# A change to a kernel

A Trainium2 kernel in Tile for eight cores. Each change is traced through the code before it is run; then its result is given, and at the end why.

## The inputs

From the reference program:

~~~python
D_MODEL = 1024
BATCH = 1
SEQ = 256
DEPTH = 2
ATT_HEADS = 8
ATT_KV_HEADS = 2
HEAD_DIM = 64
WINDOW = 128
ATT_BLOCK = 128
ATT_WIDTH = ATT_HEADS * HEAD_DIM
KV_WIDTH = ATT_KV_HEADS * HEAD_DIM
CONV_WIDTH = 512
CONV_K = 3
POOL_SIZES = (2, 4, 8, 16)
POOL_GROUP = 128
POOL_WIDTH = 512
SGU_GROUPS = 4
SGU_CHUNK = 128
SGU_WIDTH = 512
SGU_GROUP = SGU_WIDTH // SGU_GROUPS
N_BRANCH = 4
BRANCH_WIDTH = 512
IN_COLS = ATT_WIDTH + 2 * KV_WIDTH + 3 * CONV_WIDTH + POOL_WIDTH + 2 * SGU_WIDTH + N_BRANCH * D_MODEL
FFN_HIDDEN = 2816
N_EXPERTS = 8
TOP_K = 2
N_DENSE = (DEPTH + 1) // 2
N_MOE = DEPTH // 2
RMS_EPS = 1e-6
NEG_INF = -1e30
kernel_name = "hybrid_gated_multimixer_moe_trunk"
_drawn_inputs = setup_float32
def setup_float32(seed: int = 0) -> dict:
    key = jax.random.key(0)
    ks = jax.random.split(key, 24)
    nrm = lambda k, shape, scale: jax.random.normal(k, shape, jnp.float32) * scale
    gain = lambda k, shape: 1.0 + 0.05 * jax.random.normal(k, shape, jnp.float32)
    return {
        "x": nrm(ks[0], (BATCH, SEQ, D_MODEL), 1.0),
        "ln_mix_g": gain(ks[1], (DEPTH, D_MODEL)),
        "w_in": nrm(ks[2], (DEPTH, D_MODEL, IN_COLS), D_MODEL ** -0.5),
        "attn_sinks": nrm(ks[3], (DEPTH, ATT_HEADS), 1.0),
        "conv_w": nrm(ks[4], (DEPTH, CONV_K, CONV_WIDTH), CONV_K ** -0.5),
        "pool_w": nrm(ks[5], (DEPTH, len(POOL_SIZES), POOL_GROUP, POOL_GROUP), POOL_GROUP ** -0.5),
        "pool_scale": gain(ks[6], (DEPTH, POOL_WIDTH)),
        "sgu_w": nrm(ks[7], (DEPTH, SGU_GROUPS, SGU_CHUNK, SGU_CHUNK), SGU_CHUNK ** -0.5),
        "sgu_b": gain(ks[8], (DEPTH, SGU_GROUPS, SGU_CHUNK)),
        "w_branch": nrm(ks[9], (DEPTH, N_BRANCH, BRANCH_WIDTH, D_MODEL), BRANCH_WIDTH ** -0.5),
        "w_out": nrm(ks[10], (DEPTH, D_MODEL, D_MODEL), D_MODEL ** -0.5),
        "ln_ffn_g": gain(ks[11], (DEPTH, D_MODEL)),
        "dense_w_gate": nrm(ks[12], (N_DENSE, D_MODEL, FFN_HIDDEN), D_MODEL ** -0.5),
        "dense_w_up": nrm(ks[13], (N_DENSE, D_MODEL, FFN_HIDDEN), D_MODEL ** -0.5),
        "dense_w_down": nrm(ks[14], (N_DENSE, FFN_HIDDEN, D_MODEL), FFN_HIDDEN ** -0.5),
        "router_w": nrm(ks[15], (N_MOE, D_MODEL, N_EXPERTS), D_MODEL ** -0.5),
        "router_b": nrm(ks[16], (N_MOE, N_EXPERTS), 0.01),
        "moe_w_gate": nrm(ks[17], (N_MOE, N_EXPERTS, D_MODEL, FFN_HIDDEN), D_MODEL ** -0.5),
        "moe_w_up": nrm(ks[18], (N_MOE, N_EXPERTS, D_MODEL, FFN_HIDDEN), D_MODEL ** -0.5),
        "moe_w_down": nrm(ks[19], (N_MOE, N_EXPERTS, FFN_HIDDEN, D_MODEL), FFN_HIDDEN ** -0.5),
        "ln_final_g": gain(ks[20], (D_MODEL,)),
    }
def setup_float32(seed=0):
    import zlib
    import numpy as np
    out = dict(_drawn_inputs(seed))
    spreads = {}
    factors = {'attn_sinks': 2.871, 'router_b': 6.418}
    for name, (base, spread) in spreads.items():
        noise = np.random.default_rng([zlib.crc32(name.encode()), seed]).standard_normal(out[name].shape)
        drawn = base * np.exp(spread * noise) if base else spread * noise
        out[name] = __import__('jax').numpy.asarray(drawn.astype(out[name].dtype))
    for name, factor in factors.items():
        out[name] = (out[name] * factor).astype(out[name].dtype)
    return out
def setup_inputs():
    return {k: jnp.asarray(v).astype(jnp.bfloat16) for k, v in setup_float32(0).items()}
~~~

## The kernel

This version passes the check below. Parts that the changes do not touch are left out, as marked.

~~~python
import ml_dtypes
import numpy as np
import concourse.bass as bass
from concourse import mybir
F32 = mybir.dt.float32
BF = mybir.dt.bfloat16
F32R = mybir.dt.float32r
ALU = mybir.AluOpType
ACTF = mybir.ActivationFunctionType
AX = mybir.AxisListType
D = 1024
S = 256
IN_COLS = 7936
COL_Q, COL_K, COL_V, COL_C, COL_P, COL_U, COL_SV, COL_G = 0, 512, 640, 768, 2304, 2816, 3328, 3840
FH = 352
EH = 2816
NHT = 22
CAP = 96
EPS = 1e-6
ALL = ("core_a", "core_b", "hbm")
PAIR = ("core_a", "core_b")
def input_shard_spec():
    return {
        "attn_sinks": (None, ALL),
        "conv_w": (None, None, ALL),
        "pool_w": (None, PAIR, None, "hbm"),
        "pool_scale": (None, ALL),
        "sgu_w": (None, PAIR, None, None),
        "sgu_b": (None, PAIR, None),
        "w_branch": (None, "hbm", None, PAIR),
        "w_out": (None, None, ALL),
        "ln_ffn_g": (None, ALL),
        "dense_w_gate": (None, None, ALL),
        "dense_w_up": (None, None, ALL),
        "dense_w_down": (None, ALL, None),
        "moe_w_gate": (None, ALL, None, None),
        "moe_w_up": (None, ALL, None, None),
        "moe_w_down": (None, ALL, None, None),
    }
def _tables():
    p = np.arange(128)[:, None]
    f = np.arange(128)[None, :]
    ident = (p == f).astype(np.float32)
    neg = -1e30
    m_prev = np.where(f > p, 0.0, neg)
    m_cur = np.where(f <= p, 0.0, neg)
    tab = np.concatenate([ident, m_cur, m_prev], axis=1)
    bands = []
    t = np.arange(256)[None, :]
    s = np.arange(256)[:, None]
    for w in (2, 4, 8, 16):
        cnt = np.minimum(t + 1, w)
        m = ((s <= t) & (s > t - w)) / cnt - (s == t)
        bands.append(np.concatenate([m[:128, :128], m[:128, 128:], m[128:, 128:]], axis=1))
    bands = np.concatenate(bands, axis=1)
    sel = np.concatenate([np.broadcast_to(np.eye(8)[e][None, :], (128, 8)) for e in range(8)], axis=1)
    return (tab.astype(ml_dtypes.bfloat16), bands.astype(ml_dtypes.bfloat16),
            np.ascontiguousarray(sel, dtype=np.float32))
def kernel(tc, ins, outs):
    nc = tc.nc
    out = outs[0]
    pe, dve, act, pool_e, sp = nc.tensor, nc.vector, nc.scalar, nc.gpsimd, nc.sync
    pid = sp.partition_id()
    tab_np, bands_np, sel_np = _tables()
    tab_d = nc.inline_tensor(tab_np, name="tab_c")
    bands_d = nc.inline_tensor(bands_np, name="bands_c")
    sel_d = nc.inline_tensor(sel_np, name="sel_c")
    import contextlib
    es = contextlib.ExitStack()
    ET = mybir.EngineType
    with es:
        cst = es.enter_context(tc.sbuf_pool(name="cst", bufs=1))
        exch = es.enter_context(tc.sbuf_pool(name="exch", bufs=1))
        wts = es.enter_context(tc.sbuf_pool(name="wts", bufs=1))
        wk = es.enter_context(tc.sbuf_pool(name="wk", bufs=1))
        wk2 = es.enter_context(tc.sbuf_pool(name="wk2", bufs=2))
        ps = es.enter_context(tc.psum_pool(name="ps", bufs=1))
        cnt = [0]
        def T(pool, shape, dt=BF, name=None, tag=None, **kw):
            cnt[0] += 1
            nm = f"{name}_{cnt[0]}"
            return pool.tile(shape, dt, name=nm, tag=tag or nm, **kw)
        def mm(dt=F32, shape=None):
            return T(ps, shape or [128, 512], dt, name="mm", tag="mm", bufs=4)
        def sm(dt=F32, shape=None):
            return T(ps, shape or [128, 512], dt, name="sm", tag="sm", bufs=2)
        r_br = T(exch, [128, 8, 256], name="r_br")
        r_mg = T(exch, [128, 2, 8, 256], name="r_mg")
        r_x = T(exch, [128, 8, 256], name="r_x")
        r_st = T(exch, [128, 9, 2], F32, name="r_st")
        r_sf = T(exch, [128, 2, 9, 1], F32, name="r_sf")
        r_a2a = T(exch, [128, 8, 256], name="r_a2a")
        r_y = r_mg[:].rearrange("p i r f -> p (i r f)")[:, 0:1024].rearrange("p (r f) -> p r f", r=8)
        r_f = r_br[:].rearrange("p s t -> p (s t)").rearrange("p (b r d) -> p b r d", b=2, r=8)
        AG = dict(repeat="R p f -> S p R f")
        A2A = dict(rearrange="R p S f -> S p R f")
        NSEM = 24
        cc = es.enter_context(tc.collective(replica_groups=[list(range(8))],
                                            shared_outs=[r_br[:], r_mg[:], r_x[:], r_st[:], r_sf[:], r_a2a[:]], sems=NSEM))
        nsem = [0]
        es.enter_context(tc.manual_schedule(engines={ET.PE, ET.DVE, ET.Activation, ET.Pool, ET.SP}))
        def send(dst, src, kind):
            sem = cc.sems[nsem[0]]
            nsem[0] += 1
            n = cc.remote_dma_broadcast_einops(dst, src, remote_sem=sem, **kind)
            return sem, n, dst
        def land(tok):
            cc.wait_inc(tok[0], tok[1], acquire=[tok[2]])
        SYNC = mybir.DependencyInfo(mybir.DependencyClass.Sync, mybir.DependencyReason.DATA)
        def load(out_, in_, gate=None):
            i = sp.dma_start(out=out_, in_=in_)
            if gate is not None:
                tc.add_manual_dep(i.ins, gate.ins.name, SYNC, reason="load order")
        def mul(out_, a, b):
            return dve.tensor_tensor(out=out_, in0=a, in1=b, op=ALU.mult)
        XT = 45056 + 19 * 4096
        xin = T(wts, [128, 2, D], name="xin", offset=XT + 4096)
        load(xin[:, 0], ins["x"][0, 0:128])
        tab = T(cst, [128, 768], name="tab")
        ident, amask, upper, strict = tab[:, 0:128], tab[:, 128:512], tab[:, 512:640], tab[:, 640:768]
        act.dma_start(out=ident, in_=tab_d[:, 0:128])
        gmix = T(cst, [8, 128], name="gmix")
        act.dma_start(out=gmix[:], in_=ins["ln_mix_g"][0].rearrange("(k p) -> k p", p=128))
        load(xin[:, 1], ins["x"][0, 128:256])
        act.dma_start(out=tab[:, 128:384], in_=tab_d[:, 128:384])
        ones = T(cst, [128, 128], name="ones")
        dve.memset(ones[:], 1.0)
        onesf = T(cst, [128, 128], F32R, name="onesf")
        dve.memset(onesf[:].bitcast(F32), 1.0)
        identf = T(cst, [128, 128], F32, name="identf")
        mhalf = T(cst, [128, 2], F32, name="mhalf")
        pool_e.memset(mhalf[:], -0.5)
        pool_e.memset(r_st[:, 8], D * EPS)
        pool_e.memset(r_sf[:, :, 8], D * EPS)
        zpad = T(cst, [128, 258], name="zpad")
        pool_e.memset(zpad[:], 0.0)
        W_FFN = 24 * 1024 + 512
        WGU = 22 * 2048
        class MixW:
            pass
        def proj_tiles(w):
            w.w1 = T(wts, [128, 8, 384], name="w1", offset=0)
            w.w2 = T(wts, [128, 8, 256], name="w2", offset=6144)
        def rest_tiles(w):
            w.w3 = T(wts, [128, 8, 2, 256], name="w3", offset=10240)
            w.wb = T(wts, [128, 8, 256], name="wb", offset=18432)
            w.wo = T(wts, [128, 8, 128], name="wo", offset=22528)
        queue = []
        def put(total, emit, piece=2):
            queue.append([total, 0, emit, piece])
        def feed(n, gate=None):
            while n > 0 and queue:
                q = queue[0]
                m = min(max(n, 1), q[0] - q[1], q[3]) if q[3] else q[0]
                q[2](q[1], q[1] + m, gate)
                q[1] += m
                n -= m
                if q[1] == q[0]:
                    queue.pop(0)
        def load_proj(w, l):
            src = ins["w_in"][l].rearrange("(k p) c -> p k c", p=128)
            def cols(dst, off, n):
                put(2 * n // 64, lambda a, b, gate: load(dst, src[:, :, bass.ds(off, n)], gate), 0)
            cols(w.w1[:, :, 0:64], pid * 64 + COL_Q, 64)
            cols(w.w1[:, :, 64:128], pid * 64 + COL_C, 64)
            cols(w.w1[:, :, 128:192], (pid // 4) * 64 + COL_K, 64)
            cols(w.w1[:, :, 192:256], pid * 64 + (COL_C + 512), 64)
            cols(w.w1[:, :, 320:384], pid * 64 + (COL_C + 1024), 64)
            cols(w.w1[:, :, 256:320], pid * 64 + COL_U, 64)
            cols(w.w2[:, :, 0:64], (pid // 4) * 64 + COL_V, 64)
            cols(w.w2[:, :, 64:192], (pid // 2) * 128 + COL_P, 128)
            cols(w.w2[:, :, 192:256], pid * 64 + COL_SV, 64)
        def load_rest(w, l):
            src = ins["w_in"][l].rearrange("(k p) c -> p k c", p=128)
            for j in range(2):
                put(4, lambda a, b, g, j=j: load(
                    w.w3[:, 2 * a:2 * b, j, :],
                    src[:, 2 * a:2 * b, bass.ds((pid % 2) * 2048 + (pid // 2) * 256 + (COL_G + j * 1024), 256)], g), 4)
            for j in range(2):
                put(2, lambda a, b, g, j=j: load(w.wb[64 * j:64 * j + 64],
                                                 ins["w_branch"][l, j].rearrange("(r p) c -> p r c", p=64), g), 0)
            put(2, lambda a, b, g: load(w.wo[:].rearrange("p (q i) c -> p q (i c)", i=2),
                                        ins["w_out"][l].rearrange("(q p i) c -> p q (i c)", q=4, i=2), g), 0)
        mw0 = MixW()
        proj_tiles(mw0)
        rest_tiles(mw0)
        load_proj(mw0, 0)
        feed(8)
        snk = T(cst, [128, 2], name="snk")
        sp.dma_start(out=snk[:], in_=ins["attn_sinks"].rearrange("l h -> h l").broadcast_to([128, 2]),
                     allow_slow_non_contiguous=True)
        feed(4)
        convw = T(cst, [128, 2, 3], name="convw")
        sp.dma_start(out=convw[64:128], in_=ins["conv_w"].rearrange("l j c -> c l j"),
                     allow_slow_non_contiguous=True)
        feed(8)
        bands = T(cst, [128, 384], name="bands")
        sp.dma_start(out=bands[:], in_=bands_d[:, bass.ds((pid // 2) * 384, 384)])
        sgw = T(cst, [128, 2, 128], name="sgw")
        sp.dma_start(out=sgw[:], in_=ins["sgu_w"].rearrange("l g t s -> t (l g) s"))
        sgb = T(cst, [1, 2, 128], name="sgb")
        sp.dma_start(out=sgb[:], in_=ins["sgu_b"].rearrange("l g t -> g l t"))
        plw = T(cst, [128, 2, 64], name="plw")
        sp.dma_start(out=plw[:], in_=ins["pool_w"].rearrange("l g c d -> c (l g) d"))
        pls = T(cst, [64, 2], name="pls")
        sp.dma_start(out=pls[:], in_=ins["pool_scale"].rearrange("l c -> c l"), allow_slow_non_contiguous=True)
        load_rest(mw0, 0)
        feed(8)
        ppid = pool_e.partition_id()
        xown = T(cst, [128, 2, 128], name="xown")
        gow = T(cst, [128, 4], name="gow")
        sel = T(cst, [128, 8], F32, name="sel")
        rw = T(cst, [128, 8, 8], name="rw")
        rwk = T(wts, [8, 128, 8], name="rwk", offset=XT + 8192)
        rb = T(cst, [128, 8], name="rb")
        gfin = T(cst, [128, 128], name="gfin")
        iota = T(cst, [128, 8], F32, name="iota")
        def router_params(gate):
            load(sel[:], sel_d[:, bass.ds(pid * 8, 8)], gate)
            load(rwk[:], ins["router_w"][0].rearrange("(k p) e -> k p e", p=128), gate)
            load(rb[:], ins["router_b"].broadcast_to([128, 8]), gate)
            load(gfin[:], ins["ln_final_g"][None, :][:, bass.ds(pid * 128, 128)].broadcast_to([128, 128]), gate)
        feed(6)
        sp.dma_start(out=gow[:, 0:2], in_=ins["ln_ffn_g"].rearrange("l p -> p l"), allow_slow_non_contiguous=True)
        sp.dma_start(out=gow[:, 2:3], in_=ins["ln_mix_g"][1:2].rearrange("l p -> p l")[bass.ds(pid * 128, 128)],
                     allow_slow_non_contiguous=True)
        negid = T(cst, [128, 128], name="negid")
        iotm = T(cst, [128, 256], F32, name="iotm")
        scrap = T(ps, [128, 512], F32, name="scrap", tag="scrap")
        warmsrc = xin[:, 1, 0:512]
        def warm(n):
            for _ in range(n):
                pe.matmul(scrap[:], lhsT=ident, rhs=warmsrc, start=True, stop=True)
        gmixf = T(cst, [128, 8], F32, name="gmixf")
        tpg = sm(BF, [128, 1024])
        pe.transpose(tpg[:, 0:8], gmix[:], tab[0:8, 0:8])
        dve.tensor_copy(gmixf[:], tpg[:, 0:8])
        dve.tensor_copy(identf[:], ident)
        ssq = T(cst, [128, 2], F32, name="ssq")
        x0g = T(wts, [128, 8, 256], name="x0g", offset=XT + 8192)
        for b in range(2):
            junk = T(wts, [128, D], name="junk", offset=XT + b * 2048)
            act.activation(junk[:], xin[:, b], ACTF.Square, accum_out=ssq[:, b:b + 1])
        def rms_pow(out_, v):
            pool_e.tensor_tensor(out=out_, in0=v, in1=mhalf[:, 0:v.shape[1]], op=ALU.pow)
        def make_rstd(v):
            r = T(wk2, [128, 2], F32, name="rstd", tag="rstd")
            rms_pow(r[:], v)
            r32 = T(wk2, [128, 2], F32, name="r32", tag="r32")
            pool_e.tensor_scalar(out=r32[:], in0=r[:], scalar1=D ** 0.5, scalar2=None, op0=ALU.mult)
            return r, r32
        for k in range(0, 8, 2):
            tp = mm(BF, [128, 1024])
            for kk in range(2):
                for b in range(2):
                    pe.transpose(tp[:, kk * 256 + b * 128:kk * 256 + b * 128 + 128],
                                 xin[:, b, (k + kk) * 128:(k + kk + 1) * 128], ident)
            for kk in range(2):
                if kk:
                    act.activation(x0g[:, k + kk], tp[:, kk * 256:kk * 256 + 256], ACTF.Copy,
                                   scale=gmixf[:, k + kk:k + kk + 1])
                else:
# ... lines 263 to 267 left out
        def make_rbc(r):
            p = sm()
            for b in range(2):
                dgr = T(wk2, [128, 128], F32R, name="dgr", tag="dgr")
                dve.tensor_scalar(out=dgr[:], in0=identf, scalar1=r[:, b:b + 1], scalar2=D ** 0.5, op0=ALU.mult,
                                  op1=ALU.mult)
                pe.matmul(p[:, b * 128:b * 128 + 128], lhsT=onesf, rhs=dgr[:], start=True, stop=True)
            bc = T(wk2, [128, 256], F32, name="rbc", tag="rbc")
            act.copy(bc[:], p[:, 0:256])
            return bc
        def ssq_landed():
            s_ = T(wk2, [128, 2], F32, name="ssx", tag="ssx")
            dve.tensor_reduce(out=s_[:], in_=r_st[:].rearrange("p r b -> p b r"), axis=AX.X, op=ALU.add)
            return s_
        xres = T(cst, [128, 256], F32, name="xres")
        xresg = T(cst, [128, 256], F32, name="xresg")
        gowf = T(cst, [128, 4], F32, name="gowf")
        hgow = T(cst, [128, 4], F32, name="hgow")
        snkn = T(cst, [128, 2], F32, name="snkn")
        snkf = T(cst, [128, 2], F32, name="snkf")
        plsf = T(cst, [64, 2], F32, name="plsf")
        rbf = T(cst, [128, 8], F32, name="rbf")
        cvf = T(cst, [128, 2, 3], F32, name="cvf")
        diag = []
        wsT = []
        def softmax_consts():
            dve.tensor_copy(snkf[:], snk[:])
            dve.tensor_scalar(out=snkn[:], in0=snk[:], scalar1=-1.0, scalar2=None, op0=ALU.mult)
        def conv_consts():
            dve.tensor_copy(cvf[64:128], convw[64:128])
            for l in range(2):
                dg = T(cst, [128, 3, 64], name="cdiag")
                for j in range(3):
                    pool_e.tensor_scalar(out=dg[64:128, j], in0=tab[64:128, 64:128], scalar1=cvf[64:128, l, j:j + 1],
                                         scalar2=None, op0=ALU.mult)
                diag.append(dg)
        def sgu_consts():
            tp_ = sm(BF, [128, 1024])
            for l in range(2):
                pe.transpose(tp_[:, l * 128:128 + l * 128], sgw[:, l], ident)
            for l in range(2):
                w = T(cst, [128, 128], name="wsT")
                mul(w[:], tp_[:, l * 128:128 + l * 128], upper)
                wsT.append(w)
        pool_e.tensor_copy(xown[:], xin[:, :, bass.ds(ppid * 128, 128)])
        def residual_consts():
            tp_ = sm(BF, [128, 1024])
            for b in range(2):
                pe.transpose(tp_[:, b * 128:b * 128 + 128], xown[:, b], ident)
            dve.tensor_copy(gowf[:, 0:3], gow[:, 0:3])
            dve.tensor_scalar(out=hgow[:, 0:3], in0=gow[:, 0:3], scalar1=0.5, scalar2=None, op0=ALU.mult)
            dve.tensor_copy(xres[:], tp_[:, 0:256])
            dve.tensor_scalar(out=xresg[:], in0=xres[:], scalar1=gowf[:, 0:1], scalar2=None, op0=ALU.mult)
        def router_consts():
            dve.tensor_copy(rbf[:], rb[:])
            dve.tensor_scalar(out=gfin[:], in0=gfin[:], scalar1=D ** 0.5, scalar2=None, op0=ALU.mult)
            dve.tensor_scalar(out=negid[:], in0=ident, scalar1=-1024.0, scalar2=None, op0=ALU.mult)
            pool_e.iota(iotm[:], [[1, 256]], base=-1024, channel_multiplier=0, allow_small_or_imprecise_dtypes=True)
            pool_e.iota(iota[:], [[1, 8]], base=0, channel_multiplier=0, allow_small_or_imprecise_dtypes=True)
        def send_stats(sqsrc):
            warm(4)
            sq = T(wk, [128, 256], name="sq", tag="sq")
            act.activation(sq[:], sqsrc, ACTF.Square)
            p = sm()
            for b in range(2):
                gate = pe.matmul(p[:, b:b + 1], lhsT=sq[:, b * 128:b * 128 + 128], rhs=ones[:, 0:1], start=True,
                                 stop=True)
            warm(4)
            st = T(wk, [128, 2], F32, name="st", tag="st")
            dve.tensor_copy(st[:], p[:, 0:2])
            return send(r_st[:, 0:8], st[:], AG), gate
        def mixer(l, xg, tok, w, first_consts, loads):
            def proj(i):
                p = mm()
                for k in range(8):
                    pe.matmul(p[:, 0:256], lhsT=w.w1[:, k, i * 128:i * 128 + 128], rhs=xg[:, k, :],
                              start=(k == 0), stop=(k == 7))
                return p
            def vproj(b):
                p = mm()
                for k in range(8):
                    pe.matmul(p[:, 0:256], lhsT=xg[:, k, b * 128:b * 128 + 128], rhs=w.w2[:, k, :],
                              start=(k == 0), stop=(k == 7))
                return p
            if tok is None:
                rstd, r32 = rstd0
                warm(3)
                rbc = make_rbc(rstd)
                dve.tensor_copy(tab[:, 384:512], tab[:, 128:256])
                dve.tensor_scalar(out=strict, in0=tab[:, 256:384], scalar1=0.0, scalar2=None, op0=ALU.is_equal)
                dve.tensor_tensor(out=upper, in0=strict, in1=ident, op=ALU.add)
                softmax_consts()
                p1 = proj(0)
                p2 = proj(1)
            else:
                land(tok[0])
                land(tok[1])
                rstd, r32 = make_rstd(ssq_landed()[:])
                p1 = proj(0)
# ... lines 367 to 376 left out
            def gates_mm(j, i, p):
                for k in range(8):
                    pe.matmul(p[:, i * 256:i * 256 + 256],
                              lhsT=w.w3[:, k, j].rearrange("p (c i) -> p i c", i=2)[:, i],
                              rhs=xg[:, k, :], start=(k == 0), stop=(k == 7))
            def gates_act(j, p):
                g = gall[:, j]
                for i in range(2):
                    mul(g[:, i], p[:, i * 256:i * 256 + 256], rbc[:])
                act.activation(th[:, j], g, ACTF.Tanh, scale=0.5)
            mul(t1[:], p1[:, 0:256], rbc[:])
            mul(t2[:], p2[:, 0:256], rbc[:])
            if tok is None:
                conv_consts()
            p3 = proj(2)
            sc = sm()
            pe.matmul(sc[:, 0:384], lhsT=ident, rhs=amask, start=True, stop=False)
            pe.matmul(sc[:, 0:128], lhsT=t1[0:64, 0:128], rhs=t2[0:64, 0:128], start=False, stop=False)
            pe.matmul(sc[:, 128:384], lhsT=t1[0:64, 128:256], rhs=t2[0:64, 0:256], start=False, stop=True)
            mul(t3[:], p3[:, 0:256], rbc[:])
            pool_e.tensor_tensor(out=zpad[64:128, 2:258], in0=t2[64:128], in1=t3[64:128], op=ALU.mult)
            mx = T(wk2, [128, 2], F32, name="mx", tag="mx")
            dve.reduce_max(out=mx[:, 0:1], in_=sc[:, 0:128], axis=AX.X)
            dve.reduce_max(out=mx[:, 1:2], in_=sc[:, 128:384], axis=AX.X)
            nm = T(wk2, [128, 2], F32, name="nm", tag="nm")
            dve.tensor_scalar(out=nm[:], in0=mx[:], scalar1=-0.125, scalar2=snkn[:, l:l + 1], op0=ALU.mult, op1=ALU.min)
            pr = T(wk, [128, 384], name="pr", tag="pr")
            sums = T(wk2, [128, 2], F32, name="sums", tag="sums")
            se = T(wk2, [128, 2], F32, name="se", tag="se")
            act.activation(pr[:, 0:128], sc[:, 0:128], ACTF.Exp, bias=nm[:, 0:1], scale=0.125, accum_out=sums[:, 0:1])
            act.activation(pr[:, 128:384], sc[:, 128:384], ACTF.Exp, bias=nm[:, 1:2], scale=0.125,
                           accum_out=sums[:, 1:2])
            act.activation(se[:], nm[:], ACTF.Exp, bias=snkf[:, l:l + 1], scale=1.0)
            pv0 = vproj(0)
            pv1 = vproj(1)
            dve.tensor_scalar(out=vps[:, 0], in0=pv0[:, 0:256], scalar1=r32[:, 0:1], scalar2=None, op0=ALU.mult)
            act.activation(vps[:, 1], pv1[:, 0:256], ACTF.Copy, scale=r32[:, 1:2])
            pg0 = T(ps, [128, 512], F32, name="pg0", tag="y0")
            if tok is not None:
                gates_mm(0, 0, pg0)
            dve.tensor_tensor(out=sums[:], in0=sums[:], in1=se[:], op=ALU.add)
            dve.reciprocal(out=sums[:], in_=sums[:])
            prn = T(wk, [128, 384], name="prn", tag="prn")
            dve.tensor_scalar(out=prn[:, 0:128], in0=pr[:, 0:128], scalar1=sums[:, 0:1], scalar2=None, op0=ALU.mult)
            dve.tensor_scalar(out=prn[:, 128:384], in0=pr[:, 128:384], scalar1=sums[:, 1:2], scalar2=None,
                              op0=ALU.mult)
            if tok is None:
                dve.tensor_copy(plsf[:], pls[:])
            cp = mm()
            for j in range(3):
                pe.matmul(cp[64:128, 0:256], lhsT=diag[l][64:128, j], rhs=zpad[64:128, j:j + 256],
                          start=(j == 0), stop=(j == 2))
            mul(ybr[64:128, 0, 0], cp[64:128, 0:256], t1[64:128])
            pool_e.tensor_copy(ybr[64:128, 1:4, 0], ybr[64:128, 0:1, 0].broadcast_to([64, 3, 256]))
            tpp = sm(BF, [128, 1024])
            for i in range(3):
                pe.transpose(tpp[:, i * 128:i * 128 + 128], prn[:, i * 128:i * 128 + 128], ident)
            pT = T(wk, [128, 384], name="pT", tag="pT")
            dve.tensor_copy(pT[:], tpp[:, 0:384])
            pp = mm()
            pe.matmul(pp[:, 0:128], lhsT=vps[:, 0, 64:192], rhs=bands[:, 0:128], start=True, stop=True)
            pe.matmul(pp[:, 128:256], lhsT=vps[:, 0, 64:192], rhs=bands[:, 128:256], start=True, stop=False)
            pe.matmul(pp[:, 128:256], lhsT=vps[:, 1, 64:192], rhs=bands[:, 256:384], start=False, stop=True)
            pl = T(wk, [128, 256], name="pl", tag="pl")
            act.copy(pl[:], pp[:, 0:256])
            if tok is None:
                sgu_consts()
            sg = mm()
            pe.matmul(sg[0:64, 0:256].rearrange("p (b t) -> p b t", b=2), lhsT=ones[0:1, 0:64],
                      rhs=sgb[0:1, l, None, :].broadcast_to([1, 2, 128]), start=True, stop=False)
            for b in range(2):
                pe.matmul(sg[0:64, b * 128:b * 128 + 128], lhsT=vps[:, b, 192:256], rhs=wsT[l][:], start=False,
                          stop=(b == 1))
            mul(ybr[64:128, 0, 1], sg[0:64, 0:256], t3[0:64])
            o = sm()
            pe.matmul(o[0:64, 0:128], lhsT=vps[:, 0, 0:64], rhs=pT[:, 0:128], start=True, stop=True)
            pe.matmul(o[0:64, 128:256], lhsT=vps[:, 0, 0:64], rhs=pT[:, 128:256], start=True, stop=False)
            pe.matmul(o[0:64, 128:256], lhsT=vps[:, 1, 0:64], rhs=pT[:, 256:384], start=False, stop=True)
            pq = mm()
            pe.matmul(pq[0:64, 0:256], lhsT=plw[:, l], rhs=pl[:], start=True, stop=True)
            act.copy(ybr[0:64, 0, 0], o[0:64, 0:256])
            pool_e.tensor_copy(ybr[64:128, 1:4, 1], ybr[64:128, 0:1, 1].broadcast_to([64, 3, 256]))
            dve.tensor_scalar(out=ybr[0:64, 0, 1], in0=pq[0:64, 0:256], scalar1=plsf[:, l:l + 1], scalar2=None,
                              op0=ALU.mult)
            act.copy(ybr[0:64, 1:4, 0], ybr[0:64, 0:1, 0].broadcast_to([64, 3, 256]))
            last = dve.tensor_copy(ybr[0:64, 1:4, 1], ybr[0:64, 0:1, 1].broadcast_to([64, 3, 256]))
            tm = []
# ... lines 464 to 467 left out
            feed(loads[0], last)
            if tok is None:
                gates_mm(0, 0, pg0)
            gates_mm(0, 1, pg0)
            gates_act(0, pg0)
            pg1 = mm()
            for i in range(2):
                gates_mm(1, i, pg1)
            gates_act(1, pg1)
            if tok is None:
                residual_consts()
            land(tb)
            for i in range(2):
                ups = [mm(), mm()]
                for r in range(8):
                    for j in range(2):
# ... lines 484 to 494 left out
            feed(loads[1], last)
            p = mm()
            for i in range(2):
                land(tm[i])
                for r in range(8):
                    pe.matmul(p[:, 0:256], lhsT=w.wo[:, 2 * (r // 2) + i], rhs=r_mg[:, i, r],
                              start=(i == 0 and r == 0), stop=(i == 1 and r == 7))
            return p
        def new_x(src, gcol, nextg):
            xs = T(wk, [128, 256], name="xs", tag="xs")
            dve.scalar_tensor_tensor(out=xs[:], in0=src, scalar=hgow[:, gcol:gcol + 1], in1=xresg[:],
                                            op0=ALU.mult, op1=ALU.add)
            tx = send(r_x[:], xs[:], AG)
            dve.scalar_tensor_tensor(out=xres[:], in0=src, scalar=0.5, in1=xres[:], op0=ALU.mult, op1=ALU.add)
            ts, gate = send_stats(xres[:])
            if nextg is not None:
                dve.tensor_scalar(out=xresg[:], in0=xres[:], scalar1=gowf[:, nextg:nextg + 1], scalar2=None,
                                  op0=ALU.mult)
            return xs, tx, ts, gate
        wfg = T(wts, [128, 8, FH], name="wfg", offset=W_FFN)
        wfu = T(wts, [128, 8, FH], name="wfu", offset=W_FFN + 5632)
        wfd = T(wts, [128, 3, D], name="wfd", offset=W_FFN + 11264)
        for wf, nm in ((wfg, "dense_w_gate"), (wfu, "dense_w_up")):
            put(4, lambda a, b, g, wf=wf, nm=nm: load(
                wf[:, 2 * a:2 * b], ins[nm][0].rearrange("(k p) c -> p k c", p=128)[:, 2 * a:2 * b], g))
        for h in range(3):
            n = 128 if h < 2 else 96
            put(2, lambda a, b, g, h=h, n=n: load(wfd[0:n, h], ins["dense_w_down"][0, h * 128:h * 128 + n], g), 0)
        ORDER = [6, 7, 8, 9, 10, 0, 1, 2, 3, 4, 5]
        wgu, wdn = {}, {}
        def load_gu(c, q):
            t = T(wts, [128, 8, 256], name="wgu", offset=WGU + (c * 2 + q) * 4096)
            wgu[c, q] = t
            src = ins[("moe_w_gate", "moe_w_up")[q]][0, 0].rearrange("(k p) c -> p k c", p=128)
            put(4, lambda a, b, g: load(t[:, 2 * a:2 * b], src[:, 2 * a:2 * b, c * 256:c * 256 + 256], g))
        def load_dn(c):
            t = T(wts, [128, 2, D], name="wdn", offset=c * 4096)
            wdn[c] = t
            src = ins["moe_w_down"][0, 0, c * 256:c * 256 + 256].rearrange("(k p) c -> p k c", p=128)
            if c == ORDER[-1]:
                for o, w in ((0, 512), (512, 256), (768, 256)):
                    put(w // 256, lambda a, b, g, o=o, w=w: load(t[:, :, o:o + w], src[:, :, o:o + w], g), 0)
            else:
                for h in range(2):
                    put(2, lambda a, b, g, h=h: load(t[:, h], src[:, h], g), 0)
        mw1 = MixW()
        p = mixer(0, x0g, None, mw0, True, (8, 5))
        xs, tx, ts, gate = new_x(p[:, 0:256], 0, 2)
        rest_tiles(mw1)
# ... lines 544 to 552 left out
        rstd, _ = make_rstd(ssq_landed()[:])
        warmsrc = tab[:, 128:640]
        act_t = []
        rbc = None
        dacc = [T(ps, [128, 512], F32, name="dacc", tag="y0"), scrap, None, None]
        def ffn_down(h):
            n = 128 if h < 2 else 96
            for j in range(8):
                pe.matmul(dacc[j // 2][:, (j % 2) * 256:(j % 2) * 256 + 256],
                          lhsT=wfd[0:n, h, j * 128:j * 128 + 128], rhs=act_t[h][0:n], start=(h == 0 and j % 2 == 0),
                          stop=(h == 2 and j % 2 == 1))
        for h in range(3):
            n = 128 if h < 2 else 96
            pgu = mm()
            pg, pu = pgu[0:n, 0:256], pgu[0:n, 256:512]
            for dst, wf in ((pg, wfg), (pu, wfu)):
                for k in range(8):
                    pe.matmul(dst, lhsT=wf[:, k, h * 128:h * 128 + n], rhs=r_x[:, k], start=(k == 0), stop=(k == 7))
            if rbc is None:
                rbc = make_rbc(rstd)
            gs = T(wk2, [128, 256], F32, name="gs", tag="gs")
            mul(gs[0:n], pg, rbc[0:n])
            tt = T(wk2, [128, 256], F32, name="tt", tag="mt")
            act.activation(tt[0:n], gs[0:n], ACTF.Tanh, scale=0.5)
            us = T(wk2, [128, 256], F32, name="us", tag="g")
            mul(us[0:n], pu, rbc[0:n])
            dve.scalar_tensor_tensor(out=tt[0:n], in0=tt[0:n], scalar=1.0, in1=gs[0:n], op0=ALU.add, op1=ALU.mult)
            a = T(wk, [128, 256], name="a", tag=f"act{h}")
            mul(a[0:n], tt[0:n], us[0:n])
            act_t.append(a)
        dacc[2:4] = [sm(), sm()]
        for h in range(3):
            ffn_down(h)
        snd = T(wts, [128, 8, 256], name="snd", offset=XT + 4096)
        for j in range(4):
            d_ = snd[:, 2 * j:2 * j + 2].rearrange("p j t -> p (j t)")
            if j % 2:
                gate = act.copy(d_, dacc[j][:])
            else:
                dve.tensor_copy(d_, dacc[j][:])
        ta = send(r_a2a[:], snd[:], A2A)
        warm(6)
        tq = mm(BF, [128, 1024])
        for e in range(8):
            pe.transpose(tq[:, e * 8:e * 8 + 8], rwk[:, :, e], tab[0:8, 0:8])
        act.activation(rw[:], tq[:, 0:64].rearrange("p (e k) -> p k e", e=8), ACTF.Copy, scale=D ** 0.5)
        warm(2)
        load_gu(9, 1)
# ... lines 601 to 611 left out
        land(ta)
        p = mm()
        for r in range(8):
            pe.matmul(p[:, 0:256], lhsT=ident, rhs=r_a2a[:, r], start=(r == 0), stop=(r == 7))
        xs, tx, ts, gate = new_x(p[:, 0:256], 2, 1)
        feed(28, gate)
# ... lines 618 to 633 left out
        xrt = T(wk, [128, 2, 128], F32, name="xrt")
        tpx = sm()
        for b in range(2):
            pe.transpose(tpx[:, b * 128:b * 128 + 128], xres[:, b * 128:b * 128 + 128], identf)
        dve.tensor_copy(xrt[:].rearrange("p b d -> p (b d)"), tpx[:, 0:256])
        land(tx)
        lgp = sm()
        for b in range(2):
            for k in range(8):
# ... lines 643 to 647 left out
        for b in range(2):
            tp_ = mm(BF, [128, 1024])
            for k in range(8):
                pe.transpose(tp_[:, k * 128:k * 128 + 128], r_x[:, k, b * 128:b * 128 + 128], ident)
            act.activation(hn[:, b].rearrange("p k d -> p (k d)"), tp_[:], ACTF.Copy, scale=r32[:, b:b + 1])
        lg = T(wk, [128, 2, 8], F32, name="lg")
        m8 = T(wk, [128, 2, 8], F32, name="m8")
# ... lines 655 to 665 left out
        dve.tensor_tensor(out=oh[:], in0=iota[:, None, None, :].broadcast_to([128, 2, 2, 8]),
                          in1=ix[:, :, 0:2, None].broadcast_to([128, 2, 2, 8]), op=ALU.is_equal)
        dve.tensor_tensor(out=msk[:], in0=oh[:, :, 0], in1=oh[:, :, 1], op=ALU.add)
        pos = sm()
        pe.matmul(pos[:, 0:8], lhsT=negid[:], rhs=msk[:, 0], start=True, stop=False)
        pe.matmul(pos[:, 0:8], lhsT=strict, rhs=msk[:, 0], start=False, stop=True)
# ... lines 672 to 686 left out
        def pick(c0, n, pb):
            for b in range(2):
                dve.tensor_scalar(out=pb[:, b, 0:n], in0=iotm[:, c0:c0 + n], scalar1=po[:, b:b + 1], scalar2=None,
                                  op0=ALU.is_equal)
        def gather_rows(n, pb, hg):
            for k0 in (0, 4):
                q = mm()
                for k in range(4):
                    for b in range(2):
                        pe.matmul(q[:, k * n:k * n + n], lhsT=hn[:, b, k0 + k], rhs=pb[:, b, 0:n], start=(b == 0),
                                  stop=(b == 1))
                dst = hg[:, k0:k0 + 4, 0:n]
                if k0:
                    act.copy(dst, q[:, 0:4 * n].rearrange("p (k n) -> p k n", k=4))
                else:
                    dve.tensor_copy(dst, q[:, 0:4 * n].rearrange("p (k n) -> p k n", k=4))
# ... lines 703 to 716 left out
        def moe_pass(c0, n, hg, ry, last):
# ... lines 718 to 721 left out
            def scatter_weights(b):
                for e in range(8):
                    dve.tensor_scalar(out=pws[:, b, e, 0:n], in0=it, scalar1=posm[:, b, e:e + 1],
                                      scalar2=cmb[:, b, e:e + 1], op0=ALU.is_equal, op1=ALU.mult)
            def scatter_t(b):
                tq = sm(BF, [128, 1024])
                for e in range(8):
                    pe.transpose(tq[0:n, e * 128:e * 128 + 128], pws[:, b, e, 0:n], ident)
                act.copy(pwT[0:n, b].rearrange("p e t -> p (e t)"), tq[0:n, :])
            pend = None
            nd = 0
            NT = 2 * len(sum(groups[:4], []))
            spans = [(0, 512), (512, 256), (768, 256)]
            y = []
            def turn():
                ysb = T(wk, [128, 8, CAP], name="ysb", tag="ybr")
                y.extend([sm(), sm(), mm()])
                for j in range(2):
                    d_ = ysb[:, 4 * j:4 * j + 4, 0:n]
                    s_ = yt[j][:, 0:4 * n].rearrange("p (k n) -> p k n", k=4)
                    if j:
                        act.copy(d_, s_)
                    else:
                        dve.tensor_copy(d_, s_)
                return ysb
            def turn_mm(ysb):
                for t, (o, w) in zip(y, spans):
                    for i, j in enumerate(range(o // 128, (o + w) // 128)):
                        pe.matmul(t[0:n, i * 128:i * 128 + 128], lhsT=ysb[:, j, 0:n], rhs=ident, start=(i == 0),
                                  stop=False)
            def direct(hts, aa, done=None):
                def one(t, o, w, i, c, h):
                    pe.matmul(t[0:n, 0:w], lhsT=aa[:, i * n:i * n + n], rhs=wdn[c][:, h, o:o + w],
                              start=False, stop=(done is not None and i == len(hts) - 1))
# ... lines 756 to 764 left out
            def hot(k):
                h_ = mm()
                for _ in range(k):
                    pe.matmul(h_[:], lhsT=ident, rhs=warmsrc, start=True, stop=True)
            def down(hts, aa):
                nonlocal nd
                for i, (c, h) in enumerate(hts):
                    for j in range(8):
                        pe.matmul(yt[j // 4][:, (j % 4) * n:(j % 4) * n + n], lhsT=wdn[c][:, h, j * 128:j * 128 + 128],
                                  rhs=aa[:, i * n:i * n + n], start=(nd == 0 and j % 4 == 0),
                                  stop=(nd == NT - 1 and j % 4 == 3))
                    nd += 1
# ... lines 777 to 805 left out
            def done(t, o, w):
                if o == 512:
                    dve.tensor_copy(ysf[:, o:o + w], t[0:n, 0:w])
                else:
                    act.copy(ysf[:, o:o + w], t[0:n, 0:w])
# ... lines 811 to 831 left out
        def final_send(b):
            fst = T(wk2, [128, 1], F32, name="fst", tag="fst")
            jk = T(wk2, [128, 128], F32, name="jk", tag="g")
            act.activation(jk[:], xrt[:, b], ACTF.Square, accum_out=fst[:])
            fs = T(wk2, [128, 128], name="fs", tag="fs")
            mul(fs[:], xrt[:, b], gfin[:])
            return send(r_sf[:, b, 0:8], fst[:], AG), send(r_f[:, b], fs[:], AG)
# ... lines 839 to 869 left out
~~~

## The check

Each version is built for the chip and then run in the instruction-level simulator with its race detector on. The run must end, and the outputs must be finite and agree with the reference within bounds. A version can fail by a data race, a semaphore race, a deadlock, NaN or inf, wrong values, a read of memory that it has not written, or a refusal by the build. The simulator fills memory that was never written with NaN and refuses most reads of bytes that still belong to an earlier tile. Tile gives a tile its slot at its first write; tiles of one tag take their slots in the order in which the code first writes them, while other ready work may be reordered; a deadlock over slots is found when the kernel is built.

## Change 1, to the kernel above

~~~diff
--- before.py
+++ after.py
@@ -38,13 +38,6 @@
         "moe_w_down": (None, ALL, None, None),
     }
 def _tables():
-    p = np.arange(128)[:, None]
-    f = np.arange(128)[None, :]
-    ident = (p == f).astype(np.float32)
-    neg = -1e30
-    m_prev = np.where(f > p, 0.0, neg)
-    m_cur = np.where(f <= p, 0.0, neg)
-    tab = np.concatenate([ident, m_cur, m_prev], axis=1)
     bands = []
     t = np.arange(256)[None, :]
     s = np.arange(256)[:, None]
@@ -54,15 +47,13 @@
         bands.append(np.concatenate([m[:128, :128], m[:128, 128:], m[128:, 128:]], axis=1))
     bands = np.concatenate(bands, axis=1)
     sel = np.concatenate([np.broadcast_to(np.eye(8)[e][None, :], (128, 8)) for e in range(8)], axis=1)
-    return (tab.astype(ml_dtypes.bfloat16), bands.astype(ml_dtypes.bfloat16),
-            np.ascontiguousarray(sel, dtype=np.float32))
+    return (bands.astype(ml_dtypes.bfloat16), np.ascontiguousarray(sel, dtype=np.float32))
 def kernel(tc, ins, outs):
     nc = tc.nc
     out = outs[0]
     pe, dve, act, pool_e, sp = nc.tensor, nc.vector, nc.scalar, nc.gpsimd, nc.sync
     pid = sp.partition_id()
-    tab_np, bands_np, sel_np = _tables()
-    tab_d = nc.inline_tensor(tab_np, name="tab_c")
+    bands_np, sel_np = _tables()
     bands_d = nc.inline_tensor(bands_np, name="bands_c")
     sel_d = nc.inline_tensor(sel_np, name="sel_c")
     import contextlib
@@ -95,6 +86,22 @@
         AG = dict(repeat="R p f -> S p R f")
         A2A = dict(rearrange="R p S f -> S p R f")
         NSEM = 24
+        tab = T(cst, [128, 768], name="tab")
+        ident, amask, upper, strict = tab[:, 0:128], tab[:, 128:512], tab[:, 512:640], tab[:, 640:768]
+        ones = T(cst, [128, 128], name="ones")
+        dve.memset(ones[:], 1.0)
+        sml = T(cst, [24, 128], name="sml")
+        dve.memset(sml[:], 0.0)
+        onesf = T(cst, [128, 128], F32R, name="onesf")
+        dve.memset(onesf[:].bitcast(F32), 1.0)
+        zero = T(cst, [128, 128], name="zero")
+        dve.memset(zero[:], 0.0)
+        def tri(out_, in_, step, op, fill):
+            pool_e.affine_select(out=out_, in_=in_, pattern=[[step, 128]], compare_op=op, fill=fill, base=0,
+                                 channel_multiplier=-step)
+        tri(ident, ones[:], 1, ALU.is_equal, 0.0)
+        tri(tab[:, 128:256], zero[:], -1, ALU.is_ge, -1e30)
+        tri(tab[:, 256:384], zero[:], 1, ALU.is_gt, -1e30)
         cc = es.enter_context(tc.collective(replica_groups=[list(range(8))],
                                             shared_outs=[r_br[:], r_mg[:], r_x[:], r_st[:], r_sf[:], r_a2a[:]], sems=NSEM))
         nsem = [0]
@@ -116,17 +123,8 @@
         XT = 45056 + 19 * 4096
         xin = T(wts, [128, 2, D], name="xin", offset=XT + 4096)
         load(xin[:, 0], ins["x"][0, 0:128])
-        tab = T(cst, [128, 768], name="tab")
-        ident, amask, upper, strict = tab[:, 0:128], tab[:, 128:512], tab[:, 512:640], tab[:, 640:768]
-        act.dma_start(out=ident, in_=tab_d[:, 0:128])
-        gmix = T(cst, [8, 128], name="gmix")
-        act.dma_start(out=gmix[:], in_=ins["ln_mix_g"][0].rearrange("(k p) -> k p", p=128))
+        act.dma_start(out=sml[0:8], in_=ins["ln_mix_g"][0].rearrange("(k p) -> k p", p=128))
         load(xin[:, 1], ins["x"][0, 128:256])
-        act.dma_start(out=tab[:, 128:384], in_=tab_d[:, 128:384])
-        ones = T(cst, [128, 128], name="ones")
-        dve.memset(ones[:], 1.0)
-        onesf = T(cst, [128, 128], F32R, name="onesf")
-        dve.memset(onesf[:].bitcast(F32), 1.0)
         identf = T(cst, [128, 128], F32, name="identf")
         mhalf = T(cst, [128, 2], F32, name="mhalf")
         pool_e.memset(mhalf[:], -0.5)
@@ -190,25 +188,24 @@
         sp.dma_start(out=snk[:], in_=ins["attn_sinks"].rearrange("l h -> h l").broadcast_to([128, 2]),
                      allow_slow_non_contiguous=True)
         feed(4)
-        convw = T(cst, [128, 2, 3], name="convw")
-        sp.dma_start(out=convw[64:128], in_=ins["conv_w"].rearrange("l j c -> c l j"),
-                     allow_slow_non_contiguous=True)
+        sp.dma_start(out=sml[8:14, 64:128], in_=ins["conv_w"].rearrange("l j c -> (l j) c"))
+        sp.dma_start(out=sml[14:16, 0:64], in_=ins["pool_scale"][:, :])
+        sp.dma_start(out=sml[16:18], in_=ins["ln_ffn_g"][:, :])
+        sp.dma_start(out=sml[18:19], in_=ins["ln_mix_g"][1:2, bass.ds(pid * 128, 128)])
         feed(8)
         bands = T(cst, [128, 384], name="bands")
         sp.dma_start(out=bands[:], in_=bands_d[:, bass.ds((pid // 2) * 384, 384)])
         sgw = T(cst, [128, 2, 128], name="sgw")
-        sp.dma_start(out=sgw[:], in_=ins["sgu_w"].rearrange("l g t s -> t (l g) s"))
+        sp.dma_start(out=sgw[:].rearrange("p u s -> p (u s)"),
+                     in_=ins["sgu_w"].rearrange("l g (t u) s -> (l g t) (u s)", u=2))
         sgb = T(cst, [1, 2, 128], name="sgb")
         sp.dma_start(out=sgb[:], in_=ins["sgu_b"].rearrange("l g t -> g l t"))
         plw = T(cst, [128, 2, 64], name="plw")
         sp.dma_start(out=plw[:], in_=ins["pool_w"].rearrange("l g c d -> c (l g) d"))
-        pls = T(cst, [64, 2], name="pls")
-        sp.dma_start(out=pls[:], in_=ins["pool_scale"].rearrange("l c -> c l"), allow_slow_non_contiguous=True)
         load_rest(mw0, 0)
         feed(8)
         ppid = pool_e.partition_id()
         xown = T(cst, [128, 2, 128], name="xown")
-        gow = T(cst, [128, 4], name="gow")
         sel = T(cst, [128, 8], F32, name="sel")
         rw = T(cst, [128, 8, 8], name="rw")
         rwk = T(wts, [8, 128, 8], name="rwk", offset=XT + 8192)
@@ -221,9 +218,6 @@
             load(rb[:], ins["router_b"].broadcast_to([128, 8]), gate)
             load(gfin[:], ins["ln_final_g"][None, :][:, bass.ds(pid * 128, 128)].broadcast_to([128, 128]), gate)
         feed(6)
-        sp.dma_start(out=gow[:, 0:2], in_=ins["ln_ffn_g"].rearrange("l p -> p l"), allow_slow_non_contiguous=True)
-        sp.dma_start(out=gow[:, 2:3], in_=ins["ln_mix_g"][1:2].rearrange("l p -> p l")[bass.ds(pid * 128, 128)],
-                     allow_slow_non_contiguous=True)
         negid = T(cst, [128, 128], name="negid")
         iotm = T(cst, [128, 256], F32, name="iotm")
         scrap = T(ps, [128, 512], F32, name="scrap", tag="scrap")
@@ -233,7 +227,7 @@
                 pe.matmul(scrap[:], lhsT=ident, rhs=warmsrc, start=True, stop=True)
         gmixf = T(cst, [128, 8], F32, name="gmixf")
         tpg = sm(BF, [128, 1024])
-        pe.transpose(tpg[:, 0:8], gmix[:], tab[0:8, 0:8])
+        pe.transpose(tpg[:, 0:8], sml[0:8], tab[0:8, 0:8])
         dve.tensor_copy(gmixf[:], tpg[:, 0:8])
         dve.tensor_copy(identf[:], ident)
         ssq = T(cst, [128, 2], F32, name="ssq")
@@ -294,7 +288,11 @@
             dve.tensor_copy(snkf[:], snk[:])
             dve.tensor_scalar(out=snkn[:], in0=snk[:], scalar1=-1.0, scalar2=None, op0=ALU.mult)
         def conv_consts():
-            dve.tensor_copy(cvf[64:128], convw[64:128])
+            tp_ = sm(BF, [128, 1024])
+            pe.transpose(tp_[:, 0:24], sml[:], tab[0:24, 0:24])
+            dve.tensor_copy(cvf[64:128].rearrange("p l j -> p (l j)"), tp_[64:128, 8:14])
+            dve.tensor_copy(plsf[:], tp_[0:64, 14:16])
+            dve.tensor_copy(gowf[:, 0:3], tp_[:, 16:19])
             for l in range(2):
                 dg = T(cst, [128, 3, 64], name="cdiag")
                 for j in range(3):
@@ -303,19 +301,21 @@
                 diag.append(dg)
         def sgu_consts():
             tp_ = sm(BF, [128, 1024])
-            for l in range(2):
-                pe.transpose(tp_[:, l * 128:128 + l * 128], sgw[:, l], ident)
+            for i in range(4):
+                a = 64 * (i // 2)
+                pe.transpose(tp_[:, i * 64:i * 64 + 64], sgw[a:a + 64, i % 2], tab[a:a + 64, a:a + 64])
             for l in range(2):
                 w = T(cst, [128, 128], name="wsT")
-                mul(w[:], tp_[:, l * 128:128 + l * 128], upper)
+                mul(w[:].rearrange("p (t u) -> p u t", u=2),
+                    tp_[:, l * 128:128 + l * 128].rearrange("p (u t) -> p u t", u=2),
+                    upper.rearrange("p (t u) -> p u t", u=2))
                 wsT.append(w)
         pool_e.tensor_copy(xown[:], xin[:, :, bass.ds(ppid * 128, 128)])
         def residual_consts():
             tp_ = sm(BF, [128, 1024])
             for b in range(2):
                 pe.transpose(tp_[:, b * 128:b * 128 + 128], xown[:, b], ident)
-            dve.tensor_copy(gowf[:, 0:3], gow[:, 0:3])
-            dve.tensor_scalar(out=hgow[:, 0:3], in0=gow[:, 0:3], scalar1=0.5, scalar2=None, op0=ALU.mult)
+            dve.tensor_scalar(out=hgow[:, 0:3], in0=gowf[:, 0:3], scalar1=0.5, scalar2=None, op0=ALU.mult)
             dve.tensor_copy(xres[:], tp_[:, 0:256])
             dve.tensor_scalar(out=xresg[:], in0=xres[:], scalar1=gowf[:, 0:1], scalar2=None, op0=ALU.mult)
         def router_consts():
@@ -420,8 +420,6 @@
             dve.tensor_scalar(out=prn[:, 0:128], in0=pr[:, 0:128], scalar1=sums[:, 0:1], scalar2=None, op0=ALU.mult)
             dve.tensor_scalar(out=prn[:, 128:384], in0=pr[:, 128:384], scalar1=sums[:, 1:2], scalar2=None,
                               op0=ALU.mult)
-            if tok is None:
-                dve.tensor_copy(plsf[:], pls[:])
             cp = mm()
             for j in range(3):
                 pe.matmul(cp[64:128, 0:256], lhsT=diag[l][64:128, j], rhs=zpad[64:128, j:j + 256],
~~~

### Trace

1. The diff, hunk by hunk.
 - `_tables` loses `tab`; `tab_d` goes; two tables are returned.
 - New before the collective: `tab`, `ones`, `sml` [24,128] zeroed, `onesf`, `zero`, and three `affine_select` calls on Pool into `tab[:, 0:384]`.
 - The `tab` and `gmix` loads go; `ln_mix_g` lands in `sml[0:8]`.
 - `convw`, `pls` and `gow` loads become four loads into rows 8 to 18 of `sml`.
 - `sgw` gets a new layout: partition (l g t), free (u s).
 - The first transpose reads `sml[0:8]`.
 - `conv_consts` adds an `sm` tile, one transpose and three PSUM copies.
 - `sgu_consts` has four 64-row transposes into one `sm` tile and a permuted multiply.
 - `residual_consts` loses the `gowf` copy; `mixer` loses the `plsf` copy.

2. Do the generated masks equal the old table? `pattern=[[step, 128]]` with `channel_multiplier=-step` gives step*(f-p). Step 1 with `is_equal` keeps 1.0 on f=p and fills 0: the identity. Step -1 with `is_ge` keeps 0 where p-f>=0, so f<=p, else -1e30: `m_cur` at columns 128 to 255. Step 1 with `is_gt` keeps 0 where f>p: `m_prev` at 256 to 383. Columns 384 to 767 still come from the vector operations in `mixer`. The operands are SBUF tiles on Pool, with no PSUM. `ones` and `zero` are written by `dve.memset` in full before these reads, and Tile adds the cross-engine wait. The contents agree.

3. Who writes each byte of `sml` before it is read? `dve.memset(sml[:], 0.0)` covers all 24 rows. The loads then cover rows 0:8 whole, 8:14 columns 64:128, 14:16 columns 0:64, 16:18 whole and 18:19 whole. The untouched parts remain zero, so `pe.transpose(tp_[:, 0:24], sml[:], tab[0:24, 0:24])` reads no unwritten NaN. The memset-to-load and load-to-transpose dependencies go through the same tile name and are tracked. Closed.

4. Do shapes and columns match? With eight shards, `conv_w` is [2,3,64], giving 6 rows of 64; `pool_scale` is [2,64]; `ln_ffn_g` is [2,128]; `ln_mix_g` is unsharded and is sliced at `pid * 128`. After the transpose, column 8+3l+j on partitions 64:128 is conv weight (l,j), matching `cvf[64:128].rearrange("p l j -> p (l j)")`. Columns 14:16 on partitions 0:64 are `pls`. Columns 16, 17 and 18 are the old `gow` columns 0, 1 and 2. The transpose output is bf16, 24 columns at unit step, an even count, so the Trainium skill's paired-word rule for narrow transposes puts each element at its own address.

5. Are the moved copies early enough? `conv_consts` is called after `t1` and `t2` when `tok is None`. `plsf` is first read by the `ybr[0:64, 0, 1]` scaling, much later. `gowf` is first read in `residual_consts`, after the gates. Both producers are printed ahead of their readers. Closed.

6. Can the extra `sm` tile jam two slots? The printed order around it is the `tpg` tile, the tile of `make_rbc`, the new `tp_`, then `sc`. The readers of the first two (`gmixf`, `rbc`) stand before the new transpose, and its own readers are three DVE copies that need nothing later on PE. `sc` can take the other slot. No cycle appears in the printed lines; lines 263 to 267 and 367 to 376 are left out.

7. Is the SGU arithmetic right? Each core holds `sgu_w` [2,1,128,128]. The pattern `(l g t) (u s)` with u=2 has partition 64l+t and holds rows 2t and 2t+1. Strides merge: t steps 256 elements, and 64*256 = 16384 is the l stride. For i=0, a=0 and u=0: `tp_[s, t]` is W[0, 2t, s]. For i=1, u=1 lands at columns 64:128. For i=3, a=64, and columns 192:256 receive W[1, 2t+1, s]. The multiply reads `(u t)` and writes `(t u)`, with `upper` permuted alike, so `wsT[l][s, 2t+u]` is correct. The identity block `tab[64:128, 64:128]` is the diagonal block and starts on the same partition as its data. Values close.

8. What do these four transposes do on the array? `pe.transpose(tp_[:, i * 64:i * 64 + 64], sgw[a:a + 64, i % 2], tab[a:a + 64, a:a + 64])` has a contraction of 64 rows. For i=0 and 1, a=0: array rows 0 to 63. For i=2 and 3, a=64: array rows 64 to 127. Row groups are therefore {0,1} for the first pair and {2,3} for the second: disjoint row tiles. The old transposes used all 128 rows with the full `ident`.

9. Which bank do they write? `tp_` is [128,1024] bf16, 2048 bytes, one whole bank. i=1 writes bytes 128 to 255 and i=2 writes bytes 256 to 383 of the same bank, both on all 128 output partitions, so in all four quadrants. The bytes are disjoint, but the Trainium skill's PSUM page says that different row tiles cannot access one bank at the same time, and that two such writes into one bank and quadrant raise the collision, with software responsible for ordering them.

10. Does anything order i=1 before i=2? They are adjacent PE instructions; nothing stands between them but the weight load of i=2. The TensorE page of the Trainium skill says that matmuls in distinct row groups run concurrently, starting about 4 ns apart. In-order completion does not prevent that overlap. Tile's bank tracking gives two TensorE instructions queue order only, which does not suffice across row tiles. The multiplies reading `tp_` come after all four. No semaphore wait lies between the pairs. The suspicion stands.

11. Is the kernel elsewhere arranged for this? `w.wb[64*j:64*j+64]` also lies in two row halves, and there `ups = [mm(), mm()]` provides two banks, although the matmuls that use them are left out. In `sc`, the 64-row matmuls share rows 0 to 63 with each other and overlap the 128-row one. In `sg`, the one-row matmul overlaps the 128-row ones. In `cp`, all matmuls use rows 64 to 127. So the disjoint pair in one bank is new with `sgu_consts`.

12. Are the remaining places quieter? `conv_consts` writes `tp_` with a single transpose from rows 0 to 23, followed by `p3` in another tile. DVE reads PSUM as bf16 at even byte offsets (16, 28, 32), each a multiple of the element size. The `mul` in `sgu_consts` has one PSUM input and one SBUF input, which is legal.

13. Weighing. Masks, packed parameters, the SGU permutation and slot order all close. One fault remains: transposes i=1 and i=2 write one PSUM bank and the same quadrants from disjoint row tiles with only queue order between them. It is met in the first mixer, before any output. The forecast is a PSUM bank conflict reported as a race; the remaining doubt is whether the check catches a pair of PE writes to disjoint columns.

Verdict before the run: it fails with a data race (chance of passing: 17 in 100).

### Result

The version failed with a data race.

~~~text
concourse.bass_interp.WorkerRaceCondition: Worker process crashed during simulation: 1 (exit code 1), 2 (exit code 1), 3 (exit code 1), 4 (exit code 1), 5 (exit code 1), 6 (exit code 1), 7 (exit code 1), 8 (exit code 1)
Worker 1 raised bass_rust.PsumBankConflict: PSUM bank conflict (core 0): PE WRITE(sm_93_382) and the earlier PE WRITE(sm_93_382) both use PSUM bank 2, partitions 0-31, and nothing orders them: the earlier instruction is PE instruction #152 and engine PE is only synchronized with PE instructions through #130. PSUM collision: two Tensor Engine matmuls from different row tiles (stationary operands at SBUF partitions 0 and 64, tiling mode 64x128) write the same PSUM bank quadrant (partitions 0-127 and 0-127) without ordering. The PE array runs different row tiles of one tiling mode concurrently; o [cut]
Prior Instruction I-384 :  PE Matmult out=[dt.bfloat16@sm_93_382_set+64:[[1024, 128], [1, 64]]] in=[dt.bfloat16@tab_7_120_set:[[768, 64], [1, 64]], dt.bfloat16@sgw_23_174_set+128:[[256, 64], [1, 128]]] start_tensor_calc=True stop_tensor_calc=True is_transpose=True tile_size=(64, 128) tile_position=(0, 0) ldweights=False  layer=timed_kernel
Current Instruction I-385 :  PE Matmult out=[dt.bfloat16@sm_93_382_set+128:[[1024, 128], [1, 64]]] in=[dt.bfloat16@tab_7_120_set+49216:[[768, 64], [1, 64]], dt.bfloat16@sgw_23_174_set+16384:[[256, 64], [1, 128]]] start_tensor_calc=True stop_tensor_calc=True is_transpose=True tile_size=(64, 128) tile_position=(64, 0) ldweights=False  layer=timed_kernel
Prior Instruction Traceback:
File "kernel.py", line 539, in kernel
p = mixer(0, x0g, None, mw0, True, (8, 5))
File "kernel.py", line 441, in mixer
sgu_consts()
File "kernel.py", line 306, in sgu_consts
pe.transpose(tp_[:, i * 64:i * 64 + 64], sgw[a:a + 64, i
~~~

## Trying a fix

Step 10 found it: I-384 is i=1 at tile_position (0, 0), I-385 is i=2 at (64, 0), both writing `sm_93_382` in bank 2. The message is cut after "concurrently". A repair needs one bank per row tile; no other printed place mixes disjoint row tiles in one bank.

~~~diff
--- before.py
+++ after.py
@@ -301,12 +301,13 @@
                 diag.append(dg)
         def sgu_consts():
-            tp_ = sm(BF, [128, 1024])
+            tps = [sm(BF, [128, 1024]), sm(BF, [128, 1024])]
             for i in range(4):
                 a = 64 * (i // 2)
-                pe.transpose(tp_[:, i * 64:i * 64 + 64], sgw[a:a + 64, i % 2], tab[a:a + 64, a:a + 64])
+                o_ = 64 * (i % 2)
+                pe.transpose(tps[i // 2][:, o_:o_ + 64], sgw[a:a + 64, i % 2], tab[a:a + 64, a:a + 64])
             for l in range(2):
                 w = T(cst, [128, 128], name="wsT")
                 mul(w[:].rearrange("p (t u) -> p u t", u=2),
-                    tp_[:, l * 128:128 + l * 128].rearrange("p (u t) -> p u t", u=2),
+                    tps[l][:, 0:128].rearrange("p (u t) -> p u t", u=2),
                     upper.rearrange("p (t u) -> p u t", u=2))
                 wsT.append(w)
~~~

Each row half now writes its own `sm` tile, hence its own bank, so the two row tiles may overlap. Both `sm` slots are taken at once: they wait for the readers of `sc` and `tpp`, the exponentials and the `pT` copy, which stand earlier. `o` then waits for the first multiply. No slot cycle appears. The remaining doubt is a fault after `sgu_consts` that the stop hid, such as wrong values from the new layout. Chance of passing: 90 in 100.

The patched version passed the check.

The pass confirms that the two row halves in separate `sm` tiles satisfy the check, and that neither a slot deadlock nor wrong values lay behind the stop; the patched version was not run on a chip. The patch cures the fault: the row tiles may still overlap, in different banks. It gives up one more `sm` slot until the multiplies have read it. No other printed place needs mending. The sentence "A repair needs one bank per row tile" is too strict: a semaphore wait between the two row halves would also order the writes, and separate banks are the way chosen here.

## Why change 1 failed

The deciding rule is on the Trainium skill's PSUM page: different row tiles may not write one bank and quadrant at once, and software must order them. Before the change, both transposes took `sgw[:, l]` with the full `ident`, so they used all 128 rows and no disjoint row tiles existed.

A chip would likely be harmed: the page measures error 1004, or silently wrong sums at one or two columns, for such TensorE writes. This transpose pair was not run on one.

The trace in hindsight. The forecast was right. Steps 8 to 10 decided it, and they hold. The element offsets 64 and 128 in bf16 are bytes 128 and 256, as step 9 states. Step 6 on slots and step 11 on `ups` lean on left-out lines. The doubt in step 13, "whether the check catches a pair of PE writes to disjoint columns", is settled: it does. The patched version keeps the `sml` packing, the generated masks and the new `sgw` layout, which supports steps 2 to 7 in the simulator.

To carry over. When a change cuts a transpose or matmul into pieces with fewer contraction rows, list each piece's starting SBUF partition beside the PSUM bank it writes. Pieces from disjoint row tiles of one tiling mode that write one bank and quadrant need separate PSUM tiles, or a wait or an explicit drain between them, even if their columns are disjoint.
